# Parallel sink attention and gated convolution block with normalised output projection

A Trainium2 kernel in Tile, and a series of changes to it. Each change is traced through the code, then its result is given.

The kernel registers its operations in a `Plan`, which records reads and writes per buffer and key, and `flush` later orders the operations by planned start time and emits them. Phase A normalises rows of x, splits values into two F16 parts, projects them on the tensor engine for attention, and stores `x16` and the attention output to DRAM scratch. Phase B reloads `x16` through `start_b`, runs `glu`, a 31-tap convolution, layer norm and gating, then `out_mm` adds both branches into PSUM tiles for the residual and final norm. Tagged tiles share a fixed number of slots, which are handed out in the order of each tile's first registered operation and returned after its last user. Functions given to `pl.op` are stored and called later.

## The inputs

The reference program's inputs, by name, type and shape:

~~~text
x_prompt: float32 [1, 1024, 1024]
x_sample: float32 [1, 4096, 1024]
norm_g: float32 [1, 1024]
w_in: float32 [1, 1024, 2816]
attn_sink: float32 [1, 8]
dw_w: float32 [1, 31, 512]
dw_b: float32 [1, 512]
conv_ln_g: float32 [1, 512]
conv_ln_b: float32 [1, 512]
w_out: float32 [1, 1024, 1024]
final_g: float32 [1024]
~~~

## The kernel

This version passes the check below. Parts that the changes do not touch are left out, as marked.

~~~python
import math
from contextlib import ExitStack
import concourse.bass as bass
import concourse.tile as tile
from concourse import mybir
from concourse._compat import with_exitstack
from concourse.masks import make_identity
F16 = mybir.dt.float16
F32 = mybir.dt.float32
F32R = mybir.dt.float32r
I32 = mybir.dt.int32
AF = mybir.ActivationFunctionType
ALU = mybir.AluOpType
AX = mybir.AxisListType
P = 128
D = 1024
KD = D // P
H = 8
DH = 64
G = 512
NB = G // P
TAPS = 31
SIDE = 4
PAD = 15
HALO = P + PAD
HW = HALO + G + PAD
EPS = 1e-6
XSCALE = 2.0 ** 8
VSCALE = 2.0 ** -17
GAMMA = 2.0 ** 35
PSCALE = 2.0 ** 14
MSCALE = 2.0 ** -45
LNMAX = 23.0
NT_A = 10
NT_B = 12
T_K, T_V, T_Q, T_G = 0, 1, 2, 6
INF = float("inf")
class Buf:
    def __init__(self, tag, make, t=None):
        self.tag, self.make, self.t = tag, make, t
        self.state, self.left, self.last, self.live = {}, 0, 0.0, make is None
class Op:
    __slots__ = ("eng", "cost", "fn", "prio", "seq", "ndep", "succ", "ready", "start", "end", "alloc", "bufs", "add")
class Plan:
    LAT = {"PE": 0.0, "ACT": 90.0, "DVE": 70.0, "POOL": 60.0, "SP": 0.0}
    CROSS = 200.0
    DRAIN = 200.0
    NEAR = 30.0
    def __init__(self, tc):
        self.tc, self.ops, self.seq, self.shift = tc, [], 0, 0.0
        self.free = {e: 0.0 for e in self.LAT}
        self.dma = 0.0
        self.slots, self.queue = {}, {}
    def buf(self, pool, shape, dtype, tag, bufs):
        b = Buf(tag, True)
        n = self.seq
        b.make = lambda: pool.tile(shape, dtype, tag=tag, name=f"{tag}_{n}", bufs=bufs)
        if tag not in self.slots:
            self.slots[tag], self.queue[tag] = [0.0] * bufs, []
        return b
    def hold(self, *bufs):
        for b in bufs:
            b.left += 1
    def drop(self, *bufs):
        for b in bufs:
            b.left -= 1
    def op(self, eng, cost, fn, r=(), w=(), add=False):
        o = Op()
        o.add = add
        self.seq += 1
        o.eng, o.cost, o.fn, o.seq, o.prio = eng, cost, fn, self.seq, self.seq + self.shift
        o.succ, o.ready, o.end, o.start, o.alloc, o.bufs = [], 0.0, None, None, [], []
        deps = set()
        for items, write in ((r, False), (w, True)):
            for it in items:
                b, key = it if isinstance(it, tuple) else (it, None)
                if b.make and not b.state:
                    self.queue[b.tag].append(b)
                for k, (wr, rd) in b.state.items():
                    if key is None or k is None or k == key:
                        if wr is not None:
                            deps.add(wr)
                        if write:
                            deps.update(rd)
                if write:
                    if key is None:
                        b.state = {None: (o, [])}
                    else:
                        b.state[key] = (o, [])
                else:
                    b.state.setdefault(key, (None, []))[1].append(o)
                if b not in o.bufs:
                    o.bufs.append(b)
                    b.left += 1
        deps.discard(o)
        o.ndep = 0
        for d in deps:
            if d.end is None:
                d.succ.append(o)
                o.ndep += 1
            else:
                o.ready = max(o.ready, self._arrive(d, o))
        self.ops.append(o)
        return o
    def _arrive(self, d, o):
        if d.eng == o.eng:
            return d.end + self.LAT[d.eng]
        return d.end + self.CROSS + (self.DRAIN if d.eng == "PE" else 0.0)
# ... lines 109 to 119 left out
    def flush(self):
        cand = {e: [o for o in self.ops if o.eng == e and o.ndep == 0] for e in self.free}
        left, order = len(self.ops), []
        while left:
# ... lines 124 to 139 left out
            if o.add:
                self.free["POOL"] = s + 1200.0
                self.dma = max(self.dma, s + 1500.0) + o.cost
                o.end = self.dma + 3000.0
            elif o.eng == "SP":
                self.free["SP"] = s + 60.0
                self.dma = max(self.dma, s + 1200.0) + o.cost
                o.end = self.dma + 1700.0
            else:
                self.free[o.eng] = o.end = s + o.cost
            for b in o.bufs:
                if not b.live:
                    b.live = True
                    o.alloc.append(b)
                    self.slots[b.tag].remove(min(self.slots[b.tag]))
                    self.queue[b.tag].pop(0)
            for b in o.bufs:
                b.left -= 1
                b.last = max(b.last, o.end)
                if b.left == 0 and b.tag in self.slots:
                    self.slots[b.tag].append(b.last + self.CROSS)
            for n in o.succ:
                n.ndep -= 1
                n.ready = max(n.ready, self._arrive(o, n))
                if n.ndep == 0:
                    cand[n.eng].append(n)
            order.append(o)
        with self.tc.manual_schedule():
            for o in sorted(order, key=lambda o: (o.start, o.seq)):
                for b in o.alloc:
# ... lines 170 to 172 left out
def c_act(n, aps=0):
    return 93.0 + 0.834 * n + 93.0 * min(aps, 1) + 50.0 * max(aps - 1, 0)
def c_dve(n, aps=0):
    return 69.0 + n / 0.96 + 61.0 * aps
def c_dve2(n, aps=0):
    return 69.0 + n / 1.92 + 61.0 * aps
@with_exitstack
def hymba_kernel(ctx, tc, x_p, x_s, w_in, norm_g, sink, dw_w, vecs, w_out, final_g, dist, y_p, y_s):
    nc = tc.nc
    V, S, T, GP = nc.vector, nc.scalar, nc.tensor, nc.gpsimd
    PSUM = bass.MemoryType.PSUM
# ... lines 184 to 189 left out
    NG = len(groups)
    def pool(stack, name, side="left", space=None):
        kw = {} if space is None else {"space": space}
        return stack.enter_context(tc.tile_pool(name=name, bufs=1, side=side, reuse_waits="tile", **kw))
    cst = pool(ctx, "cst")
    dram = ctx.enter_context(tc.tile_pool(name="dram", bufs=1, space=bass.MemoryType.DRAM))
    psq = pool(ctx, "psq", space=PSUM)
    def perm(shape, dtype, name):
        return Buf(None, None, cst.tile(shape, dtype, name=name))
    def dbuf(shape, dtype, tag):
        return Buf(None, None, dram.tile(shape, dtype, tag=tag, name=tag))
    def dma(dst, src, nbytes, r, w):
        pl.op("SP", nbytes / 326.0, lambda: nc.sync.dma_start(dst(), src()), r=r, w=w)
    def dma_add(dst, src, nbytes, r, w):
        pl.op("POOL", nbytes / 180.0, lambda: nc.gpsimd.dma_start(dst(), src(), accum_op=ALU.add), r=r, w=w, add=True)
    def dma_t(dst, src, nbytes, r, w):
        pl.op("SP", nbytes / 177.0, lambda: nc.sync.dma_start(dst(), src(), transpose=True), r=r, w=w)
    ident = cst.tile([P, P], F32, name="ident")
    make_identity(nc, ident)
    ones = cst.tile([1, P], F32, name="ones")
# ... lines 210 to 227 left out
    psA = pool(st_a, "psA", side="right", space=PSUM)
    def small(pl_pool, n, tag, bufs=4, dt=F32, p=P):
        return pl.buf(pl_pool, [p, n], dt, tag, bufs)
    def rsqrt(sp, dst, v, pre, eng="POOL"):
        en, cost = (GP, 340 if pre == "x" else 900) if eng == "POOL" else (V, 80)
        yi = small(sp, 1, "rs_" + pre + "i", 2, I32)
        pl.op(eng, cost, lambda: en.tensor_scalar(yi.t, v.t.bitcast(I32), -0.5, 1597463007.0, ALU.mult, ALU.add), [v], [yi])
        cur, view = yi, (lambda b: b.t.bitcast(F32))
        for it in range(3):
            a, b = small(sp, 1, "rs_" + pre + "a", 2), small(sp, 1, "rs_" + pre + "b", 2)
            y = dst if it == 2 else small(sp, 1, "rs_" + pre + "y", 2)
            def step(cur=cur, view=view, a=a, b=b, y=y):
                pl.op(eng, cost + 80, lambda: en.tensor_scalar(a.t, view(cur), view(cur), v.t, ALU.mult, ALU.mult), [cur, v], [a])
                pl.op(eng, cost - 20, lambda: en.tensor_scalar(b.t, a.t, -0.5, 1.5, ALU.mult, ALU.add), [a], [b])
                pl.op(eng, cost, lambda: en.tensor_scalar(y.t, view(cur), b.t, None, ALU.mult), [cur, b], [y])
            step()
            cur, view = y, (lambda b: b.t)
    def rsqrt_neg(sp, dst, v, eng):
        en, cost = (GP, 1100) if eng == "POOL" else (V, 105)
        yi = small(sp, 1, "rn_i", 2, I32)
        pl.op(eng, cost, lambda: en.tensor_scalar(yi.t, v.t.bitcast(I32), -0.5, 1597463007.0, ALU.mult, ALU.add), [v], [yi])
        cur, view = yi, (lambda b: b.t.bitcast(F32))
        for it, c in enumerate((-3.0, -12.0, -768.0)):
            a = small(sp, 1, "rn_a", 2)
            y = dst if it == 2 else small(sp, 1, "rn_y", 2)
            def step(cur=cur, view=view, a=a, y=y, c=c):
                pl.op(eng, cost, lambda: en.tensor_scalar(a.t, view(cur), view(cur), v.t, ALU.mult, ALU.mult), [cur, v], [a])
                pl.op(eng, cost, lambda: en.tensor_scalar(y.t, a.t, c, view(cur), ALU.add, ALU.mult), [cur, a], [y])
            step()
            cur, view = y, (lambda b: b.t)
    def load_w(c, early):
        if early:
            tag = ("pe", "sg", "pe", "sg", "pe", "qst", "pe", "qst", "pe", "qst")[c]
            w = pl.buf(pat, [P, KD, P], F32, tag, {"pe": 3, "sg": 2, "qst": 2}[tag])
        else:
            w = pl.buf(pxA, [P, KD, P], F32, "xb", 2)
        dma(lambda: w.t, lambda: w_in[c], 524288, [x16[0]] if 8 <= c < NT_A else [], [w])
        if c in (3, 5, 6, 7):
            def by_k():
                for k in range(KD):
                    S.activation(w.t[:, k], w.t[:, k], AF.Copy, scale=ng.t[:, k : k + 1])
            pl.op("ACT", 2340, by_k, [ng, w], [w])
            return w
        en, cost = (V, 1200) if c < T_G else (GP, 2100)
        pl.op("DVE" if c < T_G else "POOL", cost, lambda: en.tensor_tensor(w.t, w.t, ng.t[:, :, None].to_broadcast([P, KD, P]), ALU.mult), [ng, w], [w])
        return w
    def scale_w(c, ws, early):
        n = len(ws)
        mx = small(smx, 4, "w_mx", 2)
        for i, w in enumerate(ws):
            pl.op("DVE", 1140, lambda w=w, i=i: V.tensor_reduce(mx.t[:, i : i + 1], w.t, AX.XY, ALU.max, apply_absolute_value=True), [w], [(mx, i)])
        if n > 1:
            mr = small(smx, 1, "w_mr", 1)
            pl.op("DVE", 105, lambda: V.tensor_reduce(mr.t, mx.t[:, :n], AX.X, ALU.max), [mx], [mr])
        else:
            mr = mx
        ptag, pn = "s", 3
        pt = pl.buf(psA, [P, 4, P], F32, ptag, pn)
        pl.op("PE", 110, lambda: T.transpose(pt.t[0:1, 0, :], mr.t[:, 0:1], ident), [mr], [pt])
        m1, e2 = small(smx, 1, "w_m1", 2, p=1), small(smx, 2, "w_e2", 2, p=1)
        def power():
            V.tensor_reduce(m1.t, pt.t[0:1, 0, :], AX.X, ALU.max)
            V.tensor_scalar(m1.t, m1.t, 1e-12 if c in (T_K, T_Q) else 1e-30, None, ALU.max)
            V.tensor_scalar(e2.t[:, 0:1].bitcast(I32), m1.t.bitcast(I32), 0x7F800000, None, ALU.bitwise_and)
            V.tensor_scalar(e2.t[:, 1:2].bitcast(I32), e2.t[:, 0:1].bitcast(I32), 0x7F800000, None, ALU.bitwise_xor)
        pl.op("DVE", 760, power, [pt], [m1, e2])
        pb = pl.buf(psA, [P, 4, P], F32, ptag, pn)
        pl.op("PE", 230, lambda: T.matmul(pb.t[:, 0, 0:2], ones, e2.t, start=True, stop=True), [e2], [pb])
        sg = small(smx, 1, "w_sg", 2)
        def scales():
            V.tensor_scalar(sg.t, pb.t[:, 0, 1:2], 2.0 ** 12, None, ALU.mult)
            V.tensor_scalar(ucol[:, c : c + 1], pb.t[:, 0, 0:1], 2.0 ** -13 / XSCALE, None, ALU.mult)
            if c >= T_G:
                V.tensor_scalar(ucolh[:, c : c + 1], pb.t[:, 0, 0:1], 2.0 ** -14 / XSCALE, None, ALU.mult)
        pl.op("DVE", 280, scales, [pb], [sg, (ucol_b, c), (ucolh_b, c)])
        return sg
    def split_early(c, w, sg):
        w16 = pl.buf(wtsA, [P, 2, KD, P], F16, f"wA{c}", 1)
        pl.op("ACT", c_act(1024, 1), lambda: S.activation(w16.t[:, 0], w.t, AF.Copy, scale=sg.t), [w, sg], [w16])
        pl.op("DVE", c_dve(1024, 1), lambda: V.scalar_tensor_tensor(w16.t[:, 1], w.t, sg.t, w16.t[:, 0], ALU.mult, ALU.subtract), [w, sg, w16], [w16])
        return w16
    def split_late(c):
        w = load_w(c, False)
        sg = scale_w(c, [w], False)
        w16 = pl.buf(pxA, [P, 2, KD, P], F16, "xt", 2)
        pl.op("ACT", c_act(1024, 1), lambda: S.activation(w.t, w.t, AF.Copy, scale=sg.t), [w, sg], [w])
        pl.op("ACT", c_act(1024), lambda: S.activation(w16.t[:, 0], w.t, AF.Copy), [w], [w16])
        pl.op("POOL", 2200, lambda: GP.tensor_tensor(w16.t[:, 1], w.t, w16.t[:, 0], ALU.subtract), [w, w16], [w16])
        wd = dbuf([P, 2 * KD * P], F16, f"wd{c}")
        dma(lambda: wd.t, lambda: w16.t.rearrange("p a k c -> p (a k c)"), 524288, [w16], [wd])
        return wd
    def row_scales():
        ga, ba, pw = small(smx, 4, "rs_ga", 1), small(smx, 4, "rs_ba", 1), small(smx, 4, "rs_pw", 1)
        c = NT_A + 8
        rsc, gsc = rsc_b.t, gsc_b.t
        pl.op("DVE", 105, lambda: V.scalar_tensor_tensor(ga.t, vec_sb[:, 1], -1.0, vec_sb[:, 1], ALU.mult, ALU.max), [vec_b], [ga])
        pl.op("DVE", 105, lambda: V.scalar_tensor_tensor(ba.t, vec_sb[:, 2], -1.0, vec_sb[:, 2], ALU.mult, ALU.max), [vec_b], [ba])
        pl.op("DVE", 105, lambda: V.scalar_tensor_tensor(ga.t, ga.t, LNMAX, ba.t, ALU.mult, ALU.add), [ga, ba], [ga])
        pl.op("DVE", 105, lambda: V.tensor_tensor(ga.t, ga.t, ucol[:, c : c + 4], ALU.mult), [ga] + [(ucol_b, c + i) for i in range(4)], [ga])
        pl.op("DVE", 105, lambda: V.tensor_scalar(ga.t, ga.t, 2.0 ** 31, 1e-30, ALU.mult, ALU.max), [ga], [ga])
        pl.op("DVE", 105, lambda: V.tensor_scalar(pw.t.bitcast(I32), ga.t.bitcast(I32), 0x7F800000, None, ALU.bitwise_and), [ga], [pw])
        pl.op("DVE", 105, lambda: V.tensor_scalar(gsc.bitcast(I32), pw.t.bitcast(I32), 0x7F800000, None, ALU.bitwise_xor), [pw], [gsc_b])
        pl.op("DVE", 105, lambda: V.tensor_scalar(gsc, gsc, 2.0 ** 13, None, ALU.mult), [gsc_b], [gsc_b])
        pl.op("DVE", 105, lambda: V.tensor_scalar(rsc[:, 4:8], pw.t, 2.0 ** -14, None, ALU.mult), [pw], [(rsc_b, 1)])
        pl.op("DVE", 105, lambda: V.tensor_scalar(rsc[:, 0:4], ucolh[:, T_G : T_G + 4], ucol[:, T_V : T_V + 1], 1.0 / (VSCALE * PSCALE * MSCALE), ALU.mult, ALU.mult), [(ucolh_b, T_G + i) for i in range(4)] + [(ucol_b, T_V)], [(rsc_b, 0)])
    def max_wout(k):
        w = pl.buf(pxA, [P, D], F32, "xb", 2)
        dma(lambda: w.t, lambda: w_out[:, k, :], 524288, [], [w])
        pl.op("DVE", 1130, lambda: V.tensor_reduce(wmx_b.t[:, k : k + 1], w.t, AX.X, ALU.max, apply_absolute_value=True), [w], [(wmx_b, k)])
    def scale_wout():
        mr = small(smx, 1, "w_mr", 1)
        pl.op("DVE", 105, lambda: V.tensor_tensor(wmx_b.t, wmx_b.t, rsc_b.t, ALU.mult), [wmx_b, rsc_b], [wmx_b])
        pl.op("DVE", 105, lambda: V.tensor_reduce(mr.t, wmx_b.t, AX.X, ALU.max), [wmx_b], [mr])
        pt, pb = (pl.buf(psA, [P, 4, P], F32, "s", 3) for _ in range(2))
        pl.op("PE", 110, lambda: T.transpose(pt.t[0:1, 0, :], mr.t[:, 0:1], ident), [mr], [pt])
        m1, e2 = small(smx, 1, "w_m1", 2, p=1), small(smx, 2, "w_e2", 2, p=1)
        pl.op("DVE", 210, lambda: V.tensor_reduce(m1.t, pt.t[0:1, 0, :], AX.X, ALU.max), [pt], [m1])
        pl.op("DVE", 105, lambda: V.tensor_scalar(m1.t, m1.t, 1e-30, None, ALU.max), [m1], [m1])
        pl.op("DVE", 105, lambda: V.tensor_scalar(e2.t[:, 0:1].bitcast(I32), m1.t.bitcast(I32), 0x7F800000, None, ALU.bitwise_and), [m1], [e2])
        pl.op("DVE", 105, lambda: V.tensor_scalar(e2.t[:, 1:2].bitcast(I32), e2.t[:, 0:1].bitcast(I32), 0x7F800000, None, ALU.bitwise_xor), [e2], [e2])
        pl.op("PE", 230, lambda: T.matmul(pb.t[:, 0, 0:2], ones, e2.t, start=True, stop=True), [e2], [pb])
        sg = small(smx, 1, "w_sg", 2)
        pl.op("DVE", 105, lambda: V.tensor_scalar(sg.t, pb.t[:, 0, 1:2], 2.0 ** 13, None, ALU.mult), [pb], [sg])
        pl.op("DVE", 105, lambda: V.tensor_scalar(inv_b.t, pb.t[:, 0, 0:1], 2.0 ** -14, None, ALU.mult), [pb], [inv_b])
        pl.op("DVE", 105, lambda: V.tensor_scalar(rsc_b.t, rsc_b.t, sg.t, None, ALU.mult), [rsc_b, sg], [rsc_b])
    def split_wout(k, after):
        w = pl.buf(pxA, [P, D], F32, "xb", 2)
        dma(lambda: w.t, lambda: w_out[:, k, :], 524288, [after], [w])
        sc = lambda: rsc_b.t[:, k : k + 1]
        pl.op("ACT", c_act(1024, 1), lambda: S.activation(wo.t[:, k, 0], w.t, AF.Copy, scale=sc()), [w, rsc_b], [(wo, k)])
        pl.op("DVE", c_dve(1024, 1), lambda: V.scalar_tensor_tensor(wo.t[:, k, 1], w.t, sc(), wo.t[:, k, 0], ALU.mult, ALU.subtract), [w, rsc_b, (wo, k)], [(wo, k)])
    def inproj(w16, x16):
        ps = pl.buf(psq, [P, G], F32, "mm", 4)
        for k in range(KD):
            def mm(k=k):
                for i, (a, b) in enumerate(((0, 0), (0, 1), (1, 0))):
                    T.matmul(ps.t, w16.t[:, a, k, :], x16.t[:, b, k, :], start=(k == 0 and i == 0), stop=(k == KD - 1 and i == 2))
            pl.op("PE", 648, mm, [w16, x16], [ps])
        return ps
    xscr, mscr = {}, {}
    dist_b = Buf(None, None, pat.tile([P, 2, 3 * P], F32, name="dist_sb"))
    def new_x16(gi):
        return pl.buf(pxA, [P, 2, KD, G], F16, "x16", 2)
    def prep_x(gi, x16, b, after=()):
        si, g, _ = groups[gi]
        src = seqs[si][0]
        row = (g * NB + b) * P
        xb = pl.buf(pxA, [P, D], F32, "xb", 2)
        dma(lambda: xb.t, lambda: src[row : row + P, :], 524288, list(after), [xb])
        xt = pl.buf(pxA, [P, 2, D], F16, "xt", 2)
        ms, v, rs = small(smx, 1, "ms", 2), small(smx, 1, "msv", 2), small(smx, 1, "xrs", 2)
        pl.op("ACT", c_act(1024) + 100, lambda: S.activation(xt.t[:, 1], xb.t, AF.Square, scale=1.0 / math.sqrt(D), accum_out=ms.t), [xb], [(xt, 1), ms])
        pl.op("POOL", 250, lambda: GP.tensor_scalar(v.t, ms.t, EPS, XSCALE ** -2, ALU.add, ALU.mult), [ms], [v])
        rsqrt(smx, rs, v, "x")
        split_x(x16, b, xb, xt, rs, lambda: rs.t)
        if b == NB - 1:
            store_x(gi, x16)
    def split_x(x16, b, xb, xt, rs, rv):
        pl.op("ACT", c_act(1024, 1), lambda: S.activation(xt.t[:, 0], xb.t, AF.Copy, scale=rv()), [xb, rs], [(xt, 0)])
        pl.op("DVE", c_dve(1024, 1), lambda: V.scalar_tensor_tensor(xt.t[:, 1], xb.t, rv(), xt.t[:, 0], ALU.mult, ALU.subtract), [xb, rs, (xt, 0)], [(xt, 1)])
        dma_t(lambda: x16.t[:, :, :, b * P : (b + 1) * P].rearrange("p a k t -> p (a k) t"), lambda: xt.t.rearrange("p a c -> p (a c)"), 524288, [xt], [(x16, b)])
    def store_x(gi, x16):
        xd = dbuf([P, 2 * KD * G], F16, f"xd{gi}")
        dma(lambda: xd.t, lambda: x16.t.rearrange("p a k t -> p (a k t)"), 2097152, [x16], [xd])
        xscr[gi] = xd
    def load_first(b):
        xb = pl.buf(pxA, [P, D], F32, "xb", 2) if b < 2 else pl.buf(pat, [P, D], F32, "kst", 2)
        dma(lambda: xb.t, lambda: seqs[0][0][b * P : (b + 1) * P, :], 524288, [], [xb])
        return xb
    def square_first(xbs):
        ms = [small(smx, 2, "ms4", 2) for _ in range(NB // 2)]
        for b, xb in enumerate(xbs):
            sq = pl.buf(pxA, [P, 2, D], F16, "xt", 2)
            m = ms[b // 2]
            pl.op("ACT", c_act(1024) + 190, lambda b=b, xb=xb, sq=sq, m=m: S.activation(sq.t[:, 1], xb.t, AF.Square, scale=1.0 / math.sqrt(D), accum_out=m.t[:, b % 2 : b % 2 + 1]), [xb], [sq, (m, b % 2)])
        return ms
    def prep_first(x16, xbs):
        for i, ms in enumerate(square_first(xbs)):
            v, a, rs = (small(smx, 2, t, 2) for t in ("v4", "a4", "rs4"))
            y = small(smx, 2, "y4", 2, I32)
            def chain(ms=ms, v=v, a=a, rs=rs, y=y):
                V.tensor_scalar(v.t, ms.t, EPS, XSCALE ** -2, ALU.add, ALU.mult)
                V.tensor_scalar(y.t, v.t.bitcast(I32), -0.5, 1597463007.0, ALU.mult, ALU.add)
                z = y.t.bitcast(F32)
                for it in range(3):
                    V.tensor_tensor(a.t, z, z, ALU.mult)
                    V.scalar_tensor_tensor(a.t, a.t, -0.5, v.t, ALU.mult, ALU.mult)
                    V.scalar_tensor_tensor(rs.t, a.t, 1.5, z, ALU.add, ALU.mult)
                    z = rs.t
            pl.op("DVE", 1900, chain, [ms], [v, a, rs, y])
            for b in (2 * i, 2 * i + 1):
                first_block(x16, b, xbs[b], rs, b % 2)
        store_x(0, x16)
    def first_block(x16, b, xb, rs, c):
        if b % 2 == 0:
            pl.op("DVE", c_dve2(1024, 1), lambda: V.tensor_scalar(xb.t, xb.t, rs.t[:, c : c + 1], None, ALU.mult), [xb, rs], [xb])
        else:
            pl.op("ACT", c_act(1024, 1), lambda: S.activation(xb.t, xb.t, AF.Copy, scale=rs.t[:, c : c + 1]), [xb, rs], [xb])
        for hf in range(2):
            def half(hf=hf):
                pt = pl.buf(psq, [P, G], F32, "mm", 4)
                pv = lambda: pt.t.rearrange("p (k t) -> p k t", k=4)
                dst = lambda a: x16.t[:, a, 4 * hf : 4 * hf + 4, b * P : (b + 1) * P]
                def tr():
                    for k in range(4):
                        T.transpose(pv()[:, k, :], xb.t[:, (4 * hf + k) * P : (4 * hf + k + 1) * P], ident)
# ... lines 434 to 467 left out
            def tr():
                for b in range(NB):
                    T.transpose(pt.t[:, b, :], vt.t[:, b * P : (b + 1) * P], ident)
# ... lines 471 to 476 left out
                def one(kv=kv):
                    r, o = (lo_half, hi_half) if kv == 0 else (hi_half, lo_half)
                    h = t - T_Q + 4 * kv
                    qc = VSCALE * 2.0 ** (h % 4 - 3)
                    pl.op("ACT", 600, lambda: S.activation(qst.t[r, h, :], ps.t[r], AF.Copy, scale=qc), [ps], [(qst, (h, 0))])
                    pl.op("DVE", 715, lambda: V.scalar_tensor_tensor(qst.t[o, h, :], ps.t[r], qc, qst.t[r, h, :], ALU.mult, ALU.subtract), [ps, (qst, (h, 0))], [(qst, (h, 1))])
# ... lines 483 to 487 left out
    def attention(gi, qb, cur, prev):
# ... lines 489 to 499 left out
        for kv in range(2):
            def one(kv=kv):
# ... lines 502 to 506 left out
                for hh in range(4):
                    def score(hh=hh):
                        h = kv * 4 + hh
                        s = pl.buf(psA, [P, 4, P], F32, "s", 3)
                        sv = lambda: s.t.rearrange("p a b -> p (a b)")[:, :n]
                        def mm():
                            q = qst.t[:, h, qcols]
                            T.matmul(sv(), q, kst.t[:, 2 * kv, kc0 : kc0 + n], start=True, stop=False)
                            T.matmul(sv(), q, kst.t[:, 2 * kv + 1, kc0 : kc0 + n], start=False, stop=True)
# ... lines 516 to 526 left out
                def norm():
                    V.tensor_tensor(den.t, den.t, es.t, ALU.add)
                    V.reciprocal(rc.t, den.t)
                    V.tensor_scalar(rc.t, rc.t, PSCALE, None, ALU.mult)
# ... lines 531 to 541 left out
        for i, kb in enumerate(kbs):
            vb = qb + kb
            vst = (cur if vb >= 0 else prev)["v"]
            for m, (a, lo) in enumerate(((0, 0), (0, 1), (1, 0))):
                def pv(i=i, vb=vb, vst=vst, m=m, a=a, lo=lo):
                    def mm():
                        for kv, r in enumerate((lo_half, hi_half)):
                            mov = pTs[kv].t[:, : 8 * nk, :].rearrange("p (h a i) t -> p h a i t", a=2, h=4)[:, :, a, i, :]
                            T.matmul(o.t[r], vst.t[:, vb % NB, lo, kv, :], mov, start=(i == 0 and m == 0), stop=(i == nk - 1 and m == 2))
                    pl.op("PE", 216 + 95 * (i == 0 and m == 0) + 204 * (i == len(kbs) - 1 and m == 2), mm, pTs + [vst], [o])
# ... lines 552 to 557 left out
        md = dbuf([P, 1024], F16, f"md{si}_{ab}")
        dma(lambda: md.t, lambda: mx.t.rearrange("p a j t -> p (a j t)"), 262144, [mx], [md])
        mscr[si, ab] = md
    smA = pool(st_a, "smA", side="right")
    wA, wd = {}, {}
    x16 = {0: new_x16(0)}
    own = {0: new_group(0)}
    dma(lambda: ng.t, lambda: norm_g, 4096, [], [ng])
    xbs = [load_first(0)]
    w_k = load_w(T_K, True)
    xbs += [load_first(b) for b in range(1, NB)]
    prep_first(x16[0], xbs)
    def first_weights(cs, ws=None):
        ws = ws or [load_w(c, True) for c in cs]
        sg = scale_w(cs[0], ws, True)
        for c, w in zip(cs, ws):
            wA[c] = split_early(c, w, sg)
    first_weights([T_K], [w_k])
    first_weights([T_V])
    dma(lambda: sink_sb, lambda: sink, 4096, [], [sink_b])
    pl.op("DVE", 105, lambda: V.tensor_scalar(sink_sb, sink_sb, -1.0, None, ALU.mult), [sink_b], [sink_b])
    dma(lambda: dist_b.t[:, 0], lambda: dist, 196608, [], [dist_b])
    dma(lambda: vec_sb, lambda: vecs, 6144, [], [vec_b])
    dma(lambda: taps, lambda: dw_w, 63488, [], [taps_b])
    first_weights([T_G])
    first_weights([T_G + 1])
    first_weights([2, 3, 4, 5])
    uq, uk = ucol[:, T_Q : T_Q + 1], ucol[:, T_K : T_K + 1]
    ig = [small(smx, 1, f"ig{kv}", 1) for kv in range(2)]
    for hh in range(4):
        pl.op("DVE", 105, lambda hh=hh: V.tensor_scalar(gcol[:, hh : hh + 1], uq, uk, -GAMMA * 2.0 ** -(hh + 1), ALU.mult, ALU.mult), [(ucol_b, T_Q), (ucol_b, T_K)], [(gcol_b, hh)])
# ... lines 589 to 599 left out
    def slot(gi, blocks, i, qb):
        nb = len(blocks)
        attention(gi, qb, own[gi], own.get(gi - 1))
        if gi + 2 < NG:
            for b in range(NB if i == 0 else 0):
                prep_x(gi + 2, x16[gi + 2], b)
        if gi + 1 < NG:
            for t in range(i * NT_A // nb, (i + 1) * NT_A // nb):
                group_proj(gi + 1, x16[gi + 1], own[gi + 1], own[gi], t)
    def blocks_of(gi):
        _, g, n_g = groups[gi]
        return list(range(-1 if g > 0 else 0, NB if g == n_g - 1 else NB - 1))
    for gi in range(NG - 1):
        if gi + 1 < NG:
            own[gi + 1] = new_group(gi + 1)
        if gi + 2 < NG:
            x16[gi + 2] = new_x16(gi + 2)
        blocks = blocks_of(gi)
        for i, qb in enumerate(blocks):
            slot(gi, blocks, i, qb)
            if gi < 6 and i in (1, 2):
                c = 2 * gi + i - 1
                wd[c] = split_late(NT_A + c)
        if gi >= 6:
            if gi == 6:
                row_scales()
            for k in range(4 * (gi - 6), min(KD, 4 * (gi - 6) + 4)):
                max_wout(k)
            if gi == 7:
                scale_wout()
    wB = []
    for c in range(NT_B):
        def load(c=c):
            t = pl.buf(wtsA, [P, 2, KD, P], F16, f"wA{c}", 1) if c < NT_A else pl.buf(pxA, [P, 2, KD, P], F16, "xt", 2)
            dma(lambda: t.t.rearrange("p a k c -> p (a k c)"), lambda: wd[c].t, 524288, [wd[c]], [t])
            wB.append(t)
        load()
    def start_b(gi, prev):
        si, g, n_g = groups[gi]
        x16 = new_x16(gi)
        xd = xscr[gi]
        dma(lambda: x16.t.rearrange("p a k t -> p (a k t)"), lambda: xd.t, 2097152, [xd], [x16])
        h = pl.buf(pxA, [P, 4, HW], F32, "h", 1) if gi % 2 == 0 else pl.buf(B["pb"], [P, 4, HW], F32, "h1", 1)
        if g == 0:
            pl.op("POOL", 300, lambda: GP.memset(h.t[:, :, 0:HALO], 0.0), [], [(h, "a")])
        else:
            ph = prev["h"]
            pl.op("ACT", c_act(572), lambda: S.activation(h.t[:, :, 0:HALO], ph.t[:, :, G : G + HALO], AF.Copy), [ph], [(h, "a")])
        if g == n_g - 1:
            pl.op("POOL", 100, lambda: GP.memset(h.t[:, :, HALO + G :], 0.0), [], [(h, "b")])
        return {"h": h, "x": x16, "gi": gi}
    def glu(cur, j):
        h = cur["h"]
        pv = inproj(wB[2 * j], cur["x"])
        pg = inproj(wB[2 * j + 1], cur["x"])
        th = lambda: h.t[:, j, HALO : HALO + G]
        cg = NT_A + 2 * j + 1
        pl.op("ACT", c_act(512, 1), lambda: S.activation(th(), pg.t, AF.Tanh, scale=ucolh[:, cg : cg + 1]), [pg, (ucolh_b, cg)], [(h, j)])
        pl.op("DVE", c_dve(512), lambda: V.scalar_tensor_tensor(th(), th(), 1.0, pv.t, ALU.add, ALU.mult), [pv, (h, j)], [(h, j)])
    def conv_gate(cur, j):
        ps = inproj(wB[8 + j], cur["x"])
        i = cur["gi"] % 2
        c = NT_A + 8 + j
        pl.op("ACT", c_act(512, 1), lambda: S.activation(sgc.t[:, i, j, :], ps.t, AF.Silu, scale=ucol[:, c : c + 1]), [ps, (ucol_b, c)], [(sgc, (i, j))])
        pl.op("ACT", c_act(512, 1), lambda: S.activation(sgc.t[:, i, j, :], sgc.t[:, i, j, :], AF.Copy, scale=gsc_b.t[:, j : j + 1]), [(sgc, (i, j)), gsc_b], [(sgc, (i, j))])
    for j in range(4):
        def tap(j=j, c=NT_A + 2 * j):
            pl.op("DVE", 100, lambda: V.tensor_scalar(taps[:, j, :], taps[:, j, :], ucolh[:, c : c + 1], None, ALU.mult), [taps_b, (ucolh_b, c)], [(taps_b, j)])
        tap()
    for qb in blocks_of(NG - 1):
        attention(NG - 1, qb, own[NG - 1], own[NG - 2])
    B = {}
    curs = {0: start_b(0, None)}
# ... lines 673 to 684 left out
    fg = Buf(None, None, pb.tile([P, D], F32, name="fg"))
    wo = Buf(None, None, pb.tile([P, KD, 2, D], F16, name="wo"))
    def load_out(after):
        for k in range(KD):
            split_wout(k, after)
        dma(lambda: fg.t, lambda: final_g, 524288, [after], [fg])
        pl.op("ACT", c_act(1024), lambda: S.activation(fg.t, fg.t, AF.Copy, scale=-(2.0 ** -13)), [fg], [fg])
    def gates(cur):
        cur["gates"] = True
        for j in range(4):
            conv_gate(cur, j)
    def spare(i, shape, dtype):
        return pl.buf(wtsA, shape, dtype, f"wA{i}", 1)
    def conv_chunk(b0, nb, cur, extra=None):
        n = nb * P
        o0 = (b0 + 1) * P
        h = cur["h"]
        if extra is None:
            acc = [pl.buf(pb, [P, G], F32, f"acc{j}", 2 if j < 2 else 1) for j in range(4)]
        else:
            acc = [pl.buf(pb, [P, G], F32, f"acc{j}", 2) for j in range(2)] + [spare(i, [P, G], F32) for i in extra]
        for pair in ((0, 1), (2, 3)):
            pa, side = None, SIDE if n > P and cur["gi"] else 0
            for i in range(side):
                pp = pl.buf(pb, [P, 2, G], F32, "pp" if i else "pa", 2)
                for j in pair:
                    def prod(j=j, i=i, pp=pp):
                        k = TAPS - 1 - i
                        w = taps[:, j, k : k + 1]
                        src = lambda: h.t[:, j, o0 + k : o0 + k + n]
                        hr = [(h, j), (h, "a"), (h, "b"), (taps_b, j)]
                        if i == 0:
                            pl.op("ACT", c_act(n, 2), lambda: S.activation(pp.t[:, j % 2, :n], src(), AF.Identity, scale=w, bias=vec_sb[:, 0, j : j + 1]), hr + [vec_b], [(pp, j)])
# ... lines 718 to 738 left out
        return acc
    def ln_batch(acc, nb):
        cs, mv = [], small(smB, 2 * NB, "mv", 2)
        for i in range(nb):
            c = pl.buf(psB, [P, 4, P], F32, "c", 4)
            def tr(c=c, i=i):
                for j in range(4):
                    T.transpose(c.t[:, j, :], acc[j].t[:, i * P : (i + 1) * P], ident)
# ... lines 747 to 754 left out
        y = small(smB, NB, "ly0", 2, I32)
        def chain():
            c = slice(0, nb)
            V.tensor_scalar(v.t[:, c], var(), EPS, None, ALU.add)
            V.tensor_scalar(y.t[:, c], v.t[:, c].bitcast(I32), -0.5, 1597463007.0, ALU.mult, ALU.add)
            z = y.t[:, c].bitcast(F32)
            for it in range(3):
                V.tensor_tensor(a.t[:, c], z, z, ALU.mult)
                V.scalar_tensor_tensor(a.t[:, c], a.t[:, c], -0.5, v.t[:, c], ALU.mult, ALU.mult)
                V.scalar_tensor_tensor(rs.t[:, c], a.t[:, c], 1.5, z, ALU.add, ALU.mult)
                z = rs.t[:, c]
            V.scalar_tensor_tensor(nmr.t[:, c], mean(), -1.0, z, ALU.mult, ALU.mult)
        pl.op("DVE", 1900, chain, [mv], [v, y, a, rs, nmr])
        return cs, rs, nmr
    def ln_norm(st, i):
        cs, rs, nmr = st
        xn = pl.buf(pb, [P, 4, P], F32, "xn", 2)
        pl.op("ACT", 790, lambda: S.activation(xn.t, cs[i].t, AF.Identity, bias=nmr.t[:, i : i + 1], scale=rs.t[:, i : i + 1]), [cs[i], nmr, rs], [xn])
        return xn
    def ln_act(qb, xn, cur, prev):
        own_g = (cur if qb >= 0 else prev)["gi"] % 2
        bk = pl.buf(psB, [P, 4, P], F32, "c", 4)
        def tr():
            for j in range(4):
                T.transpose(bk.t[:, j, :], xn.t[:, j, :], ident)
        pl.op("PE", 440, tr, [xn], [bk])
        z = pl.buf(pb, [P, 4, P], F32, "xn", 2)
        mc = pl.buf(pb, [P, 2, 4, P], F16, "mc", 4)
        for j in range(4):
            def act(j=j):
                pl.op("ACT", c_act(128, 2), lambda: S.activation(z.t[:, j, :], bk.t[:, j, :], AF.Silu, bias=vec_sb[:, 2, j : j + 1], scale=vec_sb[:, 1, j : j + 1]), [bk, vec_b], [(z, j)])
            act()
        pl.op("DVE", c_dve(512), lambda: V.tensor_tensor(z.t, z.t, sgc.t[:, own_g, :, (qb % NB) * P : (qb % NB + 1) * P], ALU.mult), [z] + [(sgc, (own_g, j)) for j in range(4)], [z])
        pl.op("ACT", c_act(512), lambda: S.activation(mc.t[:, 0], z.t, AF.Copy), [z], [(mc, 0)])
        pl.op("DVE", c_dve(512), lambda: V.tensor_tensor(mc.t[:, 1], z.t, mc.t[:, 0], ALU.subtract), [z, (mc, 0)], [(mc, 1)])
        return mc
    def out_mm(po, m, k0):
        for k in range(k0, k0 + 4):
            for a, b in ((0, 0), (0, 1), (1, 0)):
                def mm(k=k, a=a, b=b):
                    for hf in range(2):
                        T.matmul(
                            po[hf].t, m.t[:, a, k - k0, :], wo.t[:, k, b, hf * 512 : (hf + 1) * 512],
                            start=(k == 0 and a == 0 and b == 0), stop=(k == KD - 1 and a == 1),
                        )
                pl.op("PE", 432, mm, [(m, a) if k0 else m, (wo, k)], po)
    def out_first(gi, qb):
        si, g, n_g = groups[gi]
        ab = g * NB + qb
        ma = pl.buf(pb, [P, 2, 4, P], F16, "ma", 2)
        md = mscr[si, ab]
        dma(lambda: ma.t.rearrange("p a j t -> p (a j t)"), lambda: md.t, 262144, [md], [ma])
        po = [pl.buf(psq, [P, 512], F32, "mm", 4) for _ in range(2)]
        out_mm(po, ma, 0)
        return po
    def out_second(gi, qb, po, mc, eng="POOL"):
        en = GP if eng == "POOL" else V
        si, g, n_g = groups[gi]
        ab = g * NB + qb
        src, dst = seqs[si][0], seqs[si][1]
        out_mm(po, mc, 4)
        yb = pl.buf(pb, [P, D], F32, "yb", 3)
        ms, v, rs = small(smB, 2, "ms2", 2), small(smB, 1, "v2", 2), small(smB, 1, "r2", 2)
        late = en is V
        if late:
            dma(lambda: yb.t, lambda: src[ab * P : (ab + 1) * P, :], 524288, [], [yb])
        for hf in range(2):
            def half(hf=hf):
                xs = lambda: yb.t[:, hf * 512 : (hf + 1) * 512]
                if late:
                    pl.op("DVE", c_dve(512, 1), lambda: V.scalar_tensor_tensor(xs(), po[hf].t, inv_b.t, xs(), ALU.mult, ALU.add), [po[hf], (yb, hf), inv_b], [(yb, hf)])
                else:
                    pl.op("ACT", c_act(512), lambda: S.activation(xs(), po[hf].t, AF.Copy, scale=inv_b.t), [po[hf], inv_b], [(yb, hf)])
            half()
        if not late:
            dma_add(lambda: yb.t, lambda: src[ab * P : (ab + 1) * P, :], 524288, [yb], [yb])
        for hf in range(2):
            def square(hf=hf):
                sq = pl.buf(pb, [P, 512], mybir.dt.bfloat16, "sq", 2)
                xs = lambda: yb.t[:, hf * 512 : (hf + 1) * 512]
                pl.op("ACT", c_act(512) + 100, lambda: S.activation(sq.t, xs(), AF.Square, scale=1.0 / math.sqrt(D), accum_out=ms.t[:, hf : hf + 1]), [(yb, hf)], [sq, (ms, hf)])
            square()
        pl.op(eng, 900 if en is GP else 140, lambda: en.tensor_scalar(v.t, ms.t[:, 0:1], ms.t[:, 1:2], EPS, ALU.add, ALU.add), [ms], [v])
        rsqrt_neg(smB, rs, v, eng)
        if late:
            for hf in range(2):
                def last(c=slice(hf * 512, (hf + 1) * 512), hf=hf):
                    pl.op("DVE", c_dve(512, 1), lambda: V.scalar_tensor_tensor(yb.t[:, c], yb.t[:, c], rs.t, fg.t[:, c], ALU.mult, ALU.mult), [(yb, hf), rs, fg], [(yb, hf)])
                    dma(lambda: dst[ab * P : (ab + 1) * P, c], lambda: yb.t[:, c], 262144, [(yb, hf)], [])
                last()
            return
        pl.op("DVE", c_dve(1024, 1), lambda: V.scalar_tensor_tensor(yb.t, yb.t, rs.t, fg.t, ALU.mult, ALU.mult), [yb, rs, fg], [yb])
        dma(lambda: dst[ab * P : (ab + 1) * P, :], lambda: yb.t, 524288, [yb], [])
    curs[0]["gates"] = True
    curs[1] = start_b(1, curs[0])
    load_out(curs[1]["x"])
    for j in range(4):
        glu(curs[1], j)
    for gi in range(NG):
# ... lines 854 to 861 left out
        for b0, nb in chunks:
            acc = conv_chunk(b0, nb, cur, (6, 7) if gi == NG - 1 and nb == NB else None)
            fast = lambda qb, m: "DVE" if gi == NG - 1 and qb >= NB - m else "POOL"
            st = ln_batch(acc, nb)
            mc = {0: ln_act(b0, ln_norm(st, 0), cur, prev)}
            if gi + 1 < NG and "gates" not in curs[gi + 1]:
                gates(curs[gi + 1])
            for i in range(nb):
                po = out_first(gi, b0 + i)
                if i + 1 < nb:
                    mc[i + 1] = ln_act(b0 + i + 1, ln_norm(st, i + 1), cur, prev)
                out_second(gi, b0 + i, po, mc[i], fast(b0 + i, 2))
                if gi + 2 < NG and nb > 1:
                    if i == 0:
                        curs[gi + 2] = start_b(gi + 2, curs[gi + 1])
                    else:
                        for j in range(4)[-4 + 2 * (i - 1) :][: 2 if i < nb - 1 else 4]:
                            if j not in curs[gi + 2].setdefault("glu", []):
                                curs[gi + 2]["glu"].append(j)
                                glu(curs[gi + 2], j)
    pl.flush()
_ORDER = ["x_p", "x_s", "w_in", "norm_g", "sink", "dw_w", "vecs", "w_out", "final_g", "dist"]
def kernel(**inputs):
    import numpy as np
    import concourse.bacc as bacc
    from concourse.bass_utils import run_bass_kernel_spmd
# ... lines 888 to 891 left out
    w = a["w_in"][0]
    pair = lambda m: [m[:, (j + 4 * s) * DH : (j + 4 * s + 1) * DH] for j in range(4) for s in range(2)]
    q, k, v = w[:, 0:512], w[:, 512:640], w[:, 640:768]
    ga, val, gate, gc = w[:, 768:1280], w[:, 1280:1792], w[:, 1792:2304], w[:, 2304:2816]
# ... lines 896 to 921 left out
    args = [nc.dram_tensor(n, arrays[n].shape, F32, kind="ExternalInput").ap() for n in _ORDER]
    args.append(nc.dram_tensor("y_p", (lp, D), F32, kind="ExternalOutput").ap())
    args.append(nc.dram_tensor("y_s", (ls, D), F32, kind="ExternalOutput").ap())
# ... lines 925 to 930 left out
~~~

## The check

Each version is built for the chip and then run in the instruction-level simulator with its race detector on. The run must end, and the outputs must be finite and agree with the reference within bounds. A version can fail by a data race (a PSUM bank conflict among them), a semaphore race, a deadlock, NaN or inf, wrong values, a read of memory that it has not written, or a refusal by the build. The simulator fills memory that was never written with NaN and refuses most reads of bytes that still belong to an earlier tile. Tile gives a tile its slot at its first write; tiles of one tag take their slots in the order in which the code first writes them, while other ready work may be reordered; a deadlock over slots is found when the kernel is built.

## Change 1, to the kernel above

~~~diff
--- before.py
+++ after.py
@@ -271,7 +271,7 @@
         en, cost = (V, 1200) if c < T_G else (GP, 2100)
         pl.op("DVE" if c < T_G else "POOL", cost, lambda: en.tensor_tensor(w.t, w.t, ng.t[:, :, None].to_broadcast([P, KD, P]), ALU.mult), [ng, w], [w])
         return w
-    def scale_w(c, ws, early):
+    def absmax_w(c, ws):
         n = len(ws)
         mx = small(smx, 4, "w_mx", 2)
         for i, w in enumerate(ws):
@@ -281,6 +281,8 @@
             pl.op("DVE", 105, lambda: V.tensor_reduce(mr.t, mx.t[:, :n], AX.X, ALU.max), [mx], [mr])
         else:
             mr = mx
+        return mr
+    def scale_w(c, mr):
         ptag, pn = "s", 3
         pt = pl.buf(psA, [P, 4, P], F32, ptag, pn)
         pl.op("PE", 110, lambda: T.transpose(pt.t[0:1, 0, :], mr.t[:, 0:1], ident), [mr], [pt])
@@ -306,9 +308,11 @@
         pl.op("ACT", c_act(1024, 1), lambda: S.activation(w16.t[:, 0], w.t, AF.Copy, scale=sg.t), [w, sg], [w16])
         pl.op("DVE", c_dve(1024, 1), lambda: V.scalar_tensor_tensor(w16.t[:, 1], w.t, sg.t, w16.t[:, 0], ALU.mult, ALU.subtract), [w, sg, w16], [w16])
         return w16
-    def split_late(c):
+    def load_late(c):
         w = load_w(c, False)
-        sg = scale_w(c, [w], False)
+        return w, absmax_w(c, [w])
+    def split_late(c, w, mr):
+        sg = scale_w(c, mr)
         w16 = pl.buf(pxA, [P, 2, KD, P], F16, "xt", 2)
         pl.op("ACT", c_act(1024, 1), lambda: S.activation(w.t, w.t, AF.Copy, scale=sg.t), [w, sg], [w])
         pl.op("ACT", c_act(1024), lambda: S.activation(w16.t[:, 0], w.t, AF.Copy), [w], [w16])
@@ -356,13 +360,13 @@
         sc = lambda: rsc_b.t[:, k : k + 1]
         pl.op("ACT", c_act(1024, 1), lambda: S.activation(wo.t[:, k, 0], w.t, AF.Copy, scale=sc()), [w, rsc_b], [(wo, k)])
         pl.op("DVE", c_dve(1024, 1), lambda: V.scalar_tensor_tensor(wo.t[:, k, 1], w.t, sc(), wo.t[:, k, 0], ALU.mult, ALU.subtract), [w, rsc_b, (wo, k)], [(wo, k)])
-    def inproj(w16, x16):
+    def inproj(w16, x16, pieces=False):
         ps = pl.buf(psq, [P, G], F32, "mm", 4)
         for k in range(KD):
             def mm(k=k):
                 for i, (a, b) in enumerate(((0, 0), (0, 1), (1, 0))):
                     T.matmul(ps.t, w16.t[:, a, k, :], x16.t[:, b, k, :], start=(k == 0 and i == 0), stop=(k == KD - 1 and i == 2))
-            pl.op("PE", 648, mm, [w16, x16], [ps])
+            pl.op("PE", 648, mm, [w16] + ([(x16, ("k", k // 2, a)) for a in range(2)] if pieces else [x16]), [ps])
         return ps
     xscr, mscr = {}, {}
     dist_b = Buf(None, None, pat.tile([P, 2, 3 * P], F32, name="dist_sb"))
@@ -569,7 +573,7 @@
     prep_first(x16[0], xbs)
     def first_weights(cs, ws=None):
         ws = ws or [load_w(c, True) for c in cs]
-        sg = scale_w(cs[0], ws, True)
+        sg = scale_w(cs[0], absmax_w(cs[0], ws))
         for c, w in zip(cs, ws):
             wA[c] = split_early(c, w, sg)
     first_weights([T_K], [w_k])
@@ -616,16 +620,19 @@
             x16[gi + 2] = new_x16(gi + 2)
         blocks = blocks_of(gi)
         for i, qb in enumerate(blocks):
+            if gi < 6 and i == 1:
+                first = load_late(NT_A + 2 * gi)
             slot(gi, blocks, i, qb)
-            if gi < 6 and i in (1, 2):
-                c = 2 * gi + i - 1
-                wd[c] = split_late(NT_A + c)
-        if gi >= 6:
-            if gi == 6:
+            if gi < 6 and i == 1:
+                wd[2 * gi] = split_late(NT_A + 2 * gi, *first)
+                second = load_late(NT_A + 2 * gi + 1)
+            if gi < 6 and i == 2:
+                wd[2 * gi + 1] = split_late(NT_A + 2 * gi + 1, *second)
+            if gi in (6, 7) and i in (1, 2):
+                for k in range(2):
+                    max_wout(4 * (gi - 6) + 2 * (i - 1) + k)
+            if gi == 7 and i == 3:
                 row_scales()
-            for k in range(4 * (gi - 6), min(KD, 4 * (gi - 6) + 4)):
-                max_wout(k)
-            if gi == 7:
                 scale_wout()
     wB = []
     for c in range(NT_B):
@@ -638,7 +645,12 @@
         si, g, n_g = groups[gi]
         x16 = new_x16(gi)
         xd = xscr[gi]
-        dma(lambda: x16.t.rearrange("p a k t -> p (a k t)"), lambda: xd.t, 2097152, [xd], [x16])
+        xv = lambda: xd.t.rearrange("p (a k t) -> p a k t", a=2, k=KD)
+        for i in range(4):
+            def piece(ks=slice(2 * i, 2 * i + 2), i=i):
+                for a in range(2):
+                    dma(lambda: x16.t[:, a, ks], lambda: xv()[:, a, ks], 262144, [xd], [(x16, ("k", i, a))])
+            piece()
         h = pl.buf(pxA, [P, 4, HW], F32, "h", 1) if gi % 2 == 0 else pl.buf(B["pb"], [P, 4, HW], F32, "h1", 1)
         if g == 0:
             pl.op("POOL", 300, lambda: GP.memset(h.t[:, :, 0:HALO], 0.0), [], [(h, "a")])
@@ -650,14 +662,14 @@
         return {"h": h, "x": x16, "gi": gi}
     def glu(cur, j):
         h = cur["h"]
-        pv = inproj(wB[2 * j], cur["x"])
-        pg = inproj(wB[2 * j + 1], cur["x"])
+        pv = inproj(wB[2 * j], cur["x"], True)
+        pg = inproj(wB[2 * j + 1], cur["x"], True)
         th = lambda: h.t[:, j, HALO : HALO + G]
         cg = NT_A + 2 * j + 1
         pl.op("ACT", c_act(512, 1), lambda: S.activation(th(), pg.t, AF.Tanh, scale=ucolh[:, cg : cg + 1]), [pg, (ucolh_b, cg)], [(h, j)])
         pl.op("DVE", c_dve(512), lambda: V.scalar_tensor_tensor(th(), th(), 1.0, pv.t, ALU.add, ALU.mult), [pv, (h, j)], [(h, j)])
     def conv_gate(cur, j):
-        ps = inproj(wB[8 + j], cur["x"])
+        ps = inproj(wB[8 + j], cur["x"], True)
         i = cur["gi"] % 2
         c = NT_A + 8 + j
         pl.op("ACT", c_act(512, 1), lambda: S.activation(sgc.t[:, i, j, :], ps.t, AF.Silu, scale=ucol[:, c : c + 1]), [ps, (ucol_b, c)], [(sgc, (i, j))])
~~~

The change splits `scale_w` into `absmax_w` and `scale_w`, issues late weight loads and `w_out` maxima earlier, and has `start_b` load `x16` by eight keyed DMAs that `inproj` reads by piece. Two things are to be checked: whether each deferred DMA in `piece` moves the half `a` and slice `ks` that its key names, and whether `xb` and `w_mx` tiles held across `slot` leave an allocatable slot order.

`dma` wraps its arguments in `lambda: nc.sync.dma_start(dst(), src())`, and `pl.op` stores that function for `flush`. In `piece`, `ks` and `i` are defaults, but `a` is the local loop variable that `lambda: x16.t[:, a, ks]` and `xv()[:, a, ks]` look up when called. By then each loop has ended with `a` equal to 1. The key `("k", i, a)` is built at once, with 0 and then 1. So all eight DMAs move half 1, each slice twice, while the plan holds half 0 as written.

At `i` 1 and 2 the `prep_x` loop in `slot` is `range(0)`, and `split_late` ends the use of `first` before `second` is loaded. One of two `xb` slots and one of two `w_mx` slots is held, which leaves room.

The first matmul of `inproj` on such a tile has `b` = 0 and `k` = 0, so it reads `x16.t[:, 0, 0, :]`. Tag `x16` has two slots, already used by phase A's tiles. Those bytes still belong to an earlier `x16` tile, and the read is refused. A chip would multiply stale data.

Verdict: it reads memory that it has not written, or goes out of bounds.

Result: the version read memory that it had not written, or went out of bounds.

~~~text
RuntimeError: Attempt to read data for sbuf tensor x16_4499_7800 (id: 1220) accessed memory that's potentially conflicting with
  - x16_2931_6143 (line 57, id: 974)
~~~

## Change 2, to the kernel above

This one passes the check and is taken as given; a later change starts from it.

~~~diff
--- before.py
+++ after.py
@@ -271,7 +271,7 @@
         en, cost = (V, 1200) if c < T_G else (GP, 2100)
         pl.op("DVE" if c < T_G else "POOL", cost, lambda: en.tensor_tensor(w.t, w.t, ng.t[:, :, None].to_broadcast([P, KD, P]), ALU.mult), [ng, w], [w])
         return w
-    def scale_w(c, ws, early):
+    def absmax_w(c, ws):
         n = len(ws)
         mx = small(smx, 4, "w_mx", 2)
         for i, w in enumerate(ws):
@@ -281,6 +281,8 @@
             pl.op("DVE", 105, lambda: V.tensor_reduce(mr.t, mx.t[:, :n], AX.X, ALU.max), [mx], [mr])
         else:
             mr = mx
+        return mr
+    def scale_w(c, mr):
         ptag, pn = "s", 3
         pt = pl.buf(psA, [P, 4, P], F32, ptag, pn)
         pl.op("PE", 110, lambda: T.transpose(pt.t[0:1, 0, :], mr.t[:, 0:1], ident), [mr], [pt])
@@ -306,9 +308,11 @@
         pl.op("ACT", c_act(1024, 1), lambda: S.activation(w16.t[:, 0], w.t, AF.Copy, scale=sg.t), [w, sg], [w16])
         pl.op("DVE", c_dve(1024, 1), lambda: V.scalar_tensor_tensor(w16.t[:, 1], w.t, sg.t, w16.t[:, 0], ALU.mult, ALU.subtract), [w, sg, w16], [w16])
         return w16
-    def split_late(c):
+    def load_late(c):
         w = load_w(c, False)
-        sg = scale_w(c, [w], False)
+        return w, absmax_w(c, [w])
+    def split_late(c, w, mr):
+        sg = scale_w(c, mr)
         w16 = pl.buf(pxA, [P, 2, KD, P], F16, "xt", 2)
         pl.op("ACT", c_act(1024, 1), lambda: S.activation(w.t, w.t, AF.Copy, scale=sg.t), [w, sg], [w])
         pl.op("ACT", c_act(1024), lambda: S.activation(w16.t[:, 0], w.t, AF.Copy), [w], [w16])
@@ -356,13 +360,13 @@
         sc = lambda: rsc_b.t[:, k : k + 1]
         pl.op("ACT", c_act(1024, 1), lambda: S.activation(wo.t[:, k, 0], w.t, AF.Copy, scale=sc()), [w, rsc_b], [(wo, k)])
         pl.op("DVE", c_dve(1024, 1), lambda: V.scalar_tensor_tensor(wo.t[:, k, 1], w.t, sc(), wo.t[:, k, 0], ALU.mult, ALU.subtract), [w, rsc_b, (wo, k)], [(wo, k)])
-    def inproj(w16, x16):
+    def inproj(w16, x16, pieces=False):
         ps = pl.buf(psq, [P, G], F32, "mm", 4)
         for k in range(KD):
             def mm(k=k):
                 for i, (a, b) in enumerate(((0, 0), (0, 1), (1, 0))):
                     T.matmul(ps.t, w16.t[:, a, k, :], x16.t[:, b, k, :], start=(k == 0 and i == 0), stop=(k == KD - 1 and i == 2))
-            pl.op("PE", 648, mm, [w16, x16], [ps])
+            pl.op("PE", 648, mm, [w16] + ([(x16, ("k", k // 2, a)) for a in range(2)] if pieces else [x16]), [ps])
         return ps
     xscr, mscr = {}, {}
     dist_b = Buf(None, None, pat.tile([P, 2, 3 * P], F32, name="dist_sb"))
@@ -569,7 +573,7 @@
     prep_first(x16[0], xbs)
     def first_weights(cs, ws=None):
         ws = ws or [load_w(c, True) for c in cs]
-        sg = scale_w(cs[0], ws, True)
+        sg = scale_w(cs[0], absmax_w(cs[0], ws))
         for c, w in zip(cs, ws):
             wA[c] = split_early(c, w, sg)
     first_weights([T_K], [w_k])
@@ -616,16 +620,19 @@
             x16[gi + 2] = new_x16(gi + 2)
         blocks = blocks_of(gi)
         for i, qb in enumerate(blocks):
+            if gi < 6 and i == 1:
+                first = load_late(NT_A + 2 * gi)
             slot(gi, blocks, i, qb)
-            if gi < 6 and i in (1, 2):
-                c = 2 * gi + i - 1
-                wd[c] = split_late(NT_A + c)
-        if gi >= 6:
-            if gi == 6:
+            if gi < 6 and i == 1:
+                wd[2 * gi] = split_late(NT_A + 2 * gi, *first)
+                second = load_late(NT_A + 2 * gi + 1)
+            if gi < 6 and i == 2:
+                wd[2 * gi + 1] = split_late(NT_A + 2 * gi + 1, *second)
+            if gi in (6, 7) and i in (1, 2):
+                for k in range(2):
+                    max_wout(4 * (gi - 6) + 2 * (i - 1) + k)
+            if gi == 7 and i == 3:
                 row_scales()
-            for k in range(4 * (gi - 6), min(KD, 4 * (gi - 6) + 4)):
-                max_wout(k)
-            if gi == 7:
                 scale_wout()
     wB = []
     for c in range(NT_B):
@@ -650,14 +657,14 @@
         return {"h": h, "x": x16, "gi": gi}
     def glu(cur, j):
         h = cur["h"]
-        pv = inproj(wB[2 * j], cur["x"])
-        pg = inproj(wB[2 * j + 1], cur["x"])
+        pv = inproj(wB[2 * j], cur["x"], True)
+        pg = inproj(wB[2 * j + 1], cur["x"], True)
         th = lambda: h.t[:, j, HALO : HALO + G]
         cg = NT_A + 2 * j + 1
         pl.op("ACT", c_act(512, 1), lambda: S.activation(th(), pg.t, AF.Tanh, scale=ucolh[:, cg : cg + 1]), [pg, (ucolh_b, cg)], [(h, j)])
         pl.op("DVE", c_dve(512), lambda: V.scalar_tensor_tensor(th(), th(), 1.0, pv.t, ALU.add, ALU.mult), [pv, (h, j)], [(h, j)])
     def conv_gate(cur, j):
-        ps = inproj(wB[8 + j], cur["x"])
+        ps = inproj(wB[8 + j], cur["x"], True)
         i = cur["gi"] % 2
         c = NT_A + 8 + j
         pl.op("ACT", c_act(512, 1), lambda: S.activation(sgc.t[:, i, j, :], ps.t, AF.Silu, scale=ucol[:, c : c + 1]), [ps, (ucol_b, c)], [(sgc, (i, j))])
~~~

## Change 3, on top of change 2

~~~diff
--- before.py
+++ after.py
@@ -21,6 +21,7 @@
 NB = G // P
 TAPS = 31
 SIDE = 4
+LASTSIDE = 0, 6
 PAD = 15
 HALO = P + PAD
 HW = HALO + G + PAD
@@ -157,7 +158,7 @@
                 b.left -= 1
                 b.last = max(b.last, o.end)
                 if b.left == 0 and b.tag in self.slots:
-                    self.slots[b.tag].append(b.last + self.CROSS)
+                    self.slots[b.tag].append(b.last + self.CROSS + (400.0 if b.tag == "s" else 0.0))
             for n in o.succ:
                 n.ndep -= 1
                 n.ready = max(n.ready, self._arrive(o, n))
@@ -645,7 +646,12 @@
         si, g, n_g = groups[gi]
         x16 = new_x16(gi)
         xd = xscr[gi]
-        dma(lambda: x16.t.rearrange("p a k t -> p (a k t)"), lambda: xd.t, 2097152, [xd], [x16])
+        xv = lambda: xd.t.rearrange("p (a k t) -> p a k t", a=2, k=KD)
+        for i in range(4):
+            def piece(ks=slice(2 * i, 2 * i + 2), i=i):
+                for a in range(2):
+                    dma(lambda: x16.t[:, a, ks], lambda: xv()[:, a, ks], 262144, [xd], [(x16, ("k", i, a))])
+            piece()
         h = pl.buf(pxA, [P, 4, HW], F32, "h", 1) if gi % 2 == 0 else pl.buf(B["pb"], [P, 4, HW], F32, "h1", 1)
         if g == 0:
             pl.op("POOL", 300, lambda: GP.memset(h.t[:, :, 0:HALO], 0.0), [], [(h, "a")])
@@ -712,6 +718,8 @@
             acc = [pl.buf(pb, [P, G], F32, f"acc{j}", 2) for j in range(2)] + [spare(i, [P, G], F32) for i in extra]
         for pair in ((0, 1), (2, 3)):
             pa, side = None, SIDE if n > P and cur["gi"] else 0
+            if n > P and cur["gi"] == NG - 1:
+                side = LASTSIDE[pair[0] // 2]
             for i in range(side):
                 pp = pl.buf(pb, [P, 2, G], F32, "pp" if i else "pa", 2)
                 for j in pair:
@@ -795,16 +803,16 @@
         pl.op("ACT", c_act(512), lambda: S.activation(mc.t[:, 0], z.t, AF.Copy), [z], [(mc, 0)])
         pl.op("DVE", c_dve(512), lambda: V.tensor_tensor(mc.t[:, 1], z.t, mc.t[:, 0], ALU.subtract), [z, (mc, 0)], [(mc, 1)])
         return mc
-    def out_mm(po, m, k0):
-        for k in range(k0, k0 + 4):
+    def out_mm(po, m, k0, halves=((0, 1),)):
+        for hs, k in [(hs, k) for hs in halves for k in range(k0, k0 + 4)]:
             for a, b in ((0, 0), (0, 1), (1, 0)):
-                def mm(k=k, a=a, b=b):
-                    for hf in range(2):
+                def mm(k=k, a=a, b=b, hs=hs):
+                    for hf in hs:
                         T.matmul(
                             po[hf].t, m.t[:, a, k - k0, :], wo.t[:, k, b, hf * 512 : (hf + 1) * 512],
                             start=(k == 0 and a == 0 and b == 0), stop=(k == KD - 1 and a == 1),
                         )
-                pl.op("PE", 432, mm, [(m, a) if k0 else m, (wo, k)], po)
+                pl.op("PE", 216 * len(hs), mm, [(m, a) if k0 else m, (wo, k)], [po[hf] for hf in hs])
     def out_first(gi, qb):
         si, g, n_g = groups[gi]
         ab = g * NB + qb
@@ -819,7 +827,7 @@
         si, g, n_g = groups[gi]
         ab = g * NB + qb
         src, dst = seqs[si][0], seqs[si][1]
-        out_mm(po, mc, 4)
+        out_mm(po, mc, 4, ((0,), (1,)) if eng == "DVE" else ((0, 1),))
         yb = pl.buf(pb, [P, D], F32, "yb", 3)
         ms, v, rs = small(smB, 2, "ms2", 2), small(smB, 1, "v2", 2), small(smB, 1, "r2", 2)
         late = en is V
@@ -841,8 +849,20 @@
                 xs = lambda: yb.t[:, hf * 512 : (hf + 1) * 512]
                 pl.op("ACT", c_act(512) + 100, lambda: S.activation(sq.t, xs(), AF.Square, scale=1.0 / math.sqrt(D), accum_out=ms.t[:, hf : hf + 1]), [(yb, hf)], [sq, (ms, hf)])
             square()
-        pl.op(eng, 900 if en is GP else 140, lambda: en.tensor_scalar(v.t, ms.t[:, 0:1], ms.t[:, 1:2], EPS, ALU.add, ALU.add), [ms], [v])
-        rsqrt_neg(smB, rs, v, eng)
+        if late:
+            y, a = small(smB, 1, "y2", 2, I32), small(smB, 1, "a2", 2)
+            def chain():
+                V.tensor_scalar(v.t, ms.t[:, 0:1], ms.t[:, 1:2], EPS, ALU.add, ALU.add)
+                V.tensor_scalar(y.t, v.t.bitcast(I32), -0.5, 1597463007.0, ALU.mult, ALU.add)
+                z = y.t.bitcast(F32)
+                for c in (-3.0, -12.0, -768.0):
+                    V.tensor_scalar(a.t, z, z, v.t, ALU.mult, ALU.mult)
+                    V.tensor_scalar(rs.t, a.t, c, z, ALU.add, ALU.mult)
+                    z = rs.t
+            pl.op("DVE", 1900, chain, [ms], [v, y, a, rs])
+        else:
+            pl.op(eng, 900, lambda: en.tensor_scalar(v.t, ms.t[:, 0:1], ms.t[:, 1:2], EPS, ALU.add, ALU.add), [ms], [v])
+            rsqrt_neg(smB, rs, v, eng)
         if late:
             for hf in range(2):
                 def last(c=slice(hf * 512, (hf + 1) * 512), hf=hf):
@@ -882,7 +902,7 @@
                     if i == 0:
                         curs[gi + 2] = start_b(gi + 2, curs[gi + 1])
                     else:
-                        for j in range(4)[-4 + 2 * (i - 1) :][: 2 if i < nb - 1 else 4]:
+                        for j in range(4) if gi + 3 == NG else range(4)[-4 + 2 * (i - 1) :][: 2 if i < nb - 1 else 4]:
                             if j not in curs[gi + 2].setdefault("glu", []):
                                 curs[gi + 2]["glu"].append(j)
                                 glu(curs[gi + 2], j)
~~~

The change loads `x16` by eight keyed DMAs, sets per-pair side taps with `LASTSIDE`, splits late `out_mm` by halves, merges late root steps into `chain`, and adjusts `s` release times and `glu` order. Two things are to be checked: whether `LASTSIDE` counts give each tap exactly one contribution in `conv_chunk`, and whether each DMA in `piece`, when its lambdas run, fills the region its key names.

`LASTSIDE[pair[0] // 2]` is 0 for pair (0, 1) and 6 for pair (2, 3), used only where `n > P` in the last group. The printed side loop takes `k = TAPS - 1 - i`, so six rounds name taps 30 down to 25 once for each `j`, and zero rounds name none. That loop repeats no tap; the loop over the other taps is left out.

In `start_b`, `piece` fixes `ks` and `i` as defaults. The inner `for a in range(2)` passes `lambda: x16.t[:, a, ks]` and `lambda: xv()[:, a, ks]` to `dma`, which stores them in an operation for `flush`. `a` is read when the lambdas are called, after the loop, when it is 1. The key `("k", i, a)` was evaluated in the loop and carries 0 and 1. Eight DMAs are planned for both halves; all eight fill half 1.

In the version it starts from, `inproj(..., True)` already reads by these keys, so its matmuls count half 0 as loaded. The first one, `b` = 0 and `k` = 0, reads `x16.t[:, 0, 0, :]`, in one of two `x16` slots that phase A used. The bytes belong to an earlier `x16` tile and the read is refused; a chip would compute with stale values.

Verdict: it reads memory that it has not written, or goes out of bounds.

Result: the version read memory that it had not written, or went out of bounds.

~~~text
RuntimeError: Attempt to read data for sbuf tensor x16_4499_7799 (id: 1218) accessed memory that's potentially conflicting with
  - x16_2931_6168 (line 58, id: 977)
~~~

## Change 4, to the kernel above

~~~diff
--- before.py
+++ after.py
@@ -21,6 +21,7 @@
 NB = G // P
 TAPS = 31
 SIDE = 4
+LASTSIDE = 0, 6
 PAD = 15
 HALO = P + PAD
 HW = HALO + G + PAD
@@ -157,7 +158,7 @@
                 b.left -= 1
                 b.last = max(b.last, o.end)
                 if b.left == 0 and b.tag in self.slots:
-                    self.slots[b.tag].append(b.last + self.CROSS)
+                    self.slots[b.tag].append(b.last + self.CROSS + (400.0 if b.tag == "s" else 0.0))
             for n in o.succ:
                 n.ndep -= 1
                 n.ready = max(n.ready, self._arrive(o, n))
~~~

The change defines the constant `LASTSIDE` and adds 400 to the time at which `flush` plans a released `s` slot to be free again. Two things are to be checked: whether the order that `flush` emits with the later `s` times still respects every dependency, and whether the `s` tiles are still first written in an order that their three slots can serve without deadlock.

`op` collects `deps` and counts `o.ndep` while operations are registered, before `flush` plans their times. In `flush` a successor joins `cand` when its `ndep` reaches 0, and `n.ready` is raised to `_arrive(o, n)`, which is `d.end` plus `LAT`, or plus `CROSS` and perhaps `DRAIN`. The 400 enters neither expression; it is added only to the value appended to `self.slots["s"]`. The edges and ready rule stay the same, and each released `s` slot is planned free 400 later after its last use than before. `LASTSIDE` is a new name that no existing line reads.

The order of `s` tiles is set by `self.queue[b.tag].append(b)`, at the first operation that names each tile, so planned times cannot change it. A slot is returned when `b.left == 0`, a count of registered users with no time in it; one entry is removed per tile and one is appended, so three remain in circulation. The entry is now `b.last` + 600 instead of `b.last` + 200, further behind the last use. In `scale_w`, `power` reads `pt` and is registered before the matmul that first writes `pb`, so no holder there waits on a later `s` tile.

Verdict: it passes the check.

Result: the version passed the check.
